# A change to a kernel

A Trainium2 kernel in Tile. Each change is traced through the code before it is run; then its result is given, and at the end why.

## The inputs

From the reference program:

~~~python
D_MODEL = 1024
BATCH = 1
SEQ = 256
DEPTH = 2
A_HEADS = 4
A_KEY_DIM = 128
A_VAL_DIM = 128
A_KEY_WIDTH = A_HEADS * A_KEY_DIM
A_WIDTH = A_HEADS * A_VAL_DIM
HGRN_CHUNK = 64
B_WIDTH = D_MODEL - A_WIDTH
B_BLOCKS = 8
B_BLOCK_DIM = B_WIDTH // B_BLOCKS
B_CONV = 4
RG_C = 8.0
C_HEADS = 16
C_HEAD_DIM = D_MODEL // C_HEADS
Q_BLOCK = 128
D_FF = 2816
FFN_CONV = 3
EPS = 1e-6
N_EVEN = (DEPTH + 1) // 2
N_ODD = DEPTH // 2
EVEN_SIZES = (A_KEY_WIDTH, A_KEY_WIDTH, A_WIDTH, A_WIDTH, B_WIDTH, B_WIDTH)
EVEN_IN = sum(EVEN_SIZES)
ODD_SIZES = (D_MODEL, D_MODEL, D_MODEL, C_HEADS)
ODD_IN = sum(ODD_SIZES)
CTX_LEN = 256
GRID_W = 64
NORM_EPS = 1e-6
HY_WIDTH = 1024
HY_SHORT = 3
HY_EMB = 33
HY_BANDS = (HY_EMB - 1) // 2
HY_HIDDEN = 64
HY_TARGET = 1e-2
HY_SHORT_DECAY_PCT = 0.3
HY_LONG_DECAY_PCT = 1.5
ATT_HEADS = 8
ATT_KV_HEADS = 2
HEAD_DIM = 128
ATT_WIDTH = ATT_HEADS * HEAD_DIM
ROPE_THETA = 10000.0
EVEN_MIX = HY_WIDTH + ATT_WIDTH
EVEN_IN_2 = sum(EVEN_SPLITS)
ML_V = 256
def setup_inputs(seed=0):
    out = dict(first_inputs(seed))
    for name, value in second_inputs(seed + 1).items():
        if name != "x":
            out[name + "_2"] = value
    return out
def setup_inputs(seed=0):
    import zlib
    import numpy as np
    out = dict(_drawn_inputs(seed))
    spreads = {}
    factors = {'hgrn_lb_logits': 8.0,
     'rg_ba': 8.0,
     'rg_bx': 8.0,
     'ffn_conv_b': 4.518,
     'b_mod_2': 2.692,
     'g_pre_2': 5.813,
     'g_post_2': 7.382,
     'e_conv_b_2': 8.0,
     'e_filt_freq_2': 8.0,
     'e_q_norm_2': 8.0,
     'e_k_norm_2': 8.0,
     'o_conv_b_2': 200.0,
     'o_head_norm_2': 139.481}
    for name, (base, spread) in spreads.items():
        noise = np.random.default_rng([zlib.crc32(name.encode()), seed]).standard_normal(out[name].shape)
        drawn = base * np.exp(spread * noise) if base else spread * noise
        out[name] = jnp.asarray(drawn.astype(out[name].dtype))
    for name, factor in factors.items():
        out[name] = (out[name] * factor).astype(out[name].dtype)
    return out
~~~

## The kernel

This version passes the check below. Parts that the changes do not touch are left out, as marked.

~~~python
from contextlib import ExitStack
import numpy as np
import concourse.bass as bass
import concourse.tile as tile
from concourse import mybir
F32 = mybir.dt.float32
F32R = mybir.dt.float32r
BF16 = mybir.dt.bfloat16
U32 = mybir.dt.uint32
ACT = mybir.ActivationFunctionType
ALU = mybir.AluOpType
AX = mybir.AxisListType
PSUM = bass.MemoryType.PSUM
P = 128
T = 256
D = 1024
EPS = 1e-6
VCOLS = [
# ... lines 19 to 21 left out
    ("gpre", 16), ("gpost", 16), ("cond", 16), ("bmod", 48), ("ecw", 72), ("ecb", 24),
    ("fb1", 1), ("ffr", 1), ("fb2", 1), ("hyb", 8), ("qn", 1), ("kn", 1),
    ("ocw", 48), ("ocb", 16), ("gateb", 1),
]
VOFF, _n = {}, 0
for _k, _c in VCOLS:
# ... lines 28 to 33 stand in the diff
    V, S, G, PE = nc.vector, nc.scalar, nc.gpsimd, nc.tensor
    cst = es.enter_context(tc.tile_pool(name="cst", bufs=1))
    class _Small:
        pools = {n: es.enter_context(tc.tile_pool(name=f"sm{n}", bufs=b)) for n, b in (("x", 6), ("c", 4))}
        cur = "x"
        def tile(self, *a, **k):
            return self.pools[self.cur].tile(*a, **k)
    sm = _Small()
    wx = es.enter_context(tc.tile_pool(name="wx", bufs=3))
    hx = es.enter_context(tc.tile_pool(name="hx", bufs=1))
    pp = es.enter_context(tc.tile_pool(name="pp", bufs=2, space=PSUM))
    def tt(o, a, b, op, eng=None):
        (eng or V).tensor_tensor(out=o, in0=a, in1=b, op=op)
    def tsc(o, a, s1, s2=None, op0=ALU.mult, op1=None, eng=None):
        if s2 is None:
            (eng or V).tensor_scalar(out=o, in0=a, scalar1=s1, scalar2=None, op0=op0)
        else:
            (eng or V).tensor_scalar(out=o, in0=a, scalar1=s1, scalar2=s2, op0=op0, op1=op1)
    def stt(o, a, s, b, op0, op1, **kw):
        V.scalar_tensor_tensor(out=o, in0=a, scalar=s, in1=b, op0=op0, op1=op1, **kw)
    def act(o, a, f, **kw):
# ... lines 55 to 60 stand in the diff
        PE.matmul(o, lhsT=l, rhs=r, start=start, stop=stop)
    def r3(o, ks):
        n = len(ks)
        for i, ((lh, ll), (rh, rl)) in enumerate(ks):
            mm(o, lh, rh, i == 0, False)
            mm(o, lh, rl, False, False)
# ... lines 67 to 74 left out
    ident = cst.tile([P, P], F32, name="ident")
# ... lines 76 to 82 left out
    def vc(name, i, n=1):
        o = VOFF[name] + i
        return vt[:, o:o + n]
    class Weights:
# ... lines 87 to 92 stand in the diff
            raw = p.tile([P, 1024], F32, name=f"{g}raw", tag=f"{g}raw", bufs=self.nraw)
            self.eng.dma_start(out=raw, in_=self.src[i])
            hi = p.tile([P, 1024], F32R, name=f"{g}hi", tag=f"{g}hi")
            lo = p.tile([P, 1024], F32R, name=f"{g}lo", tag=f"{g}lo")
            act(hi, raw, ACT.Copy)
            tt(lo, raw, f32(hi), ALU.subtract)
            return hi, lo
    def rstd(ss, n, mul):
        ms = sm.tile([P, 16], F32, name="ms")[:, 0:n]
        rs = sm.tile([P, 16], F32, name="rs")[:, 0:n]
        tsc(ms, ss, mul, EPS, ALU.mult, ALU.add)
        G.tensor_tensor(out=rs, in0=ms, in1=nhalf[:, 0:n], op=ALU.pow)
        return rs
# ... lines 106 to 112 stand in the diff
            n = xs[t] if inplace else pool.tile([P, D], F32, name=f"{tagx}xn", tag=f"{tagx}xn", bufs=2)
            tsc(n, xs[t], rs)
            xn.append(n)
        xh = hp.tile([P, 8, T], F32R, name=f"{htag}h", tag=f"{htag}h")
        xl = hp.tile([P, 8, T], F32R, name=f"{htag}l", tag=f"{htag}l")
        for j in range(4):
            pt = pp.tile([P, 2, T], F32, name="pt", tag=ps, bufs=4 if ps == "acc" else 2)
            for kk in range(2):
                for t in range(2):
# ... lines 122 to 128 stand in the diff
                    tsc(tmp[:, kk, :], pt[:, kk, :], scale(k), bias(k), ALU.mult, ALU.add)
                tt(xl[:, 2 * j:2 * j + 2, :], tmp, f32(xh[:, 2 * j:2 * j + 2, :]), ALU.subtract)
                continue
            for kk in range(2):
                k = 2 * j + kk
                sc = scale(k)
# ... lines 135 to 140 left out
    def projB(W, h, n=2, ps="mm"):
        p = pp.tile([P, 2, T], F32, name="pj", tag=ps, bufs=2)
        for m in range(n):
            hi, lo = W.next()
            r3(p[:, m, :], [((hi[:, k * P:(k + 1) * P], lo[:, k * P:(k + 1) * P]),
                             (h[0][:, k, :], h[1][:, k, :])) for k in range(8)])
        return p
    def projA(W, h, ps="mm"):
        p = pp.tile([P, 2, T], F32, name="pj", tag=ps, bufs=2)
        ws = [W.next(), W.next()]
        for t in range(2):
            r3(p[:, t, :], [((h[0][:, k, t * P:(t + 1) * P], h[1][:, k, t * P:(t + 1) * P]),
                             tuple(w[:, (k % 4) * T:(k % 4 + 1) * T] for w in ws[k // 4])) for k in range(8)])
# ... lines 154 to 183 stand in the diff
    def layer(fill_row, scale, bias, body):
        with tc.tile_pool(name="row", bufs=1, reuse_waits="tile") as pr:
            row = pr.tile([P, D], F32, name="grow")
            fill_row(row)
            h = norm_x(scale, bias)
            acc = body(h)
            with tc.tile_pool(name="pst", bufs=1, reuse_waits="tile") as pq:
# ... lines 191 to 196 left out
    def layer_hgrn(h):
        with tc.tile_pool(name="p1", bufs=1, reuse_waits="tile") as p1:
            W = Weights(A["w_e0"], wx, "x", 4, nc.sync)
# ... lines 200 to 203 left out
            mx, e = lb[:, 0], lb[:, 1:4]
# ... lines 205 to 311 left out
            mh = hx.tile([P, 8, T], F32R, name="hh", tag="hh")
# ... lines 313 to 340 left out
            for t in range(2):
# ... lines 342 to 348 left out
                sq = t4("sq", (P, 4, P), 1, "sq")
                act(sq, p, ACT.Square)
                ss = sm.tile([P, 4], F32, name="ss4")
                V.tensor_reduce(out=ss, in_=sq, axis=AX.X, op=ALU.add)
                rs = rstd(ss, 4, 1.0 / P)
# ... lines 354 to 356 left out
            for j in range(2):
                p = pp.tile([P, 2, T], F32, name="oTp", tag="acc", bufs=4)
                for m in range(2):
                    for t in range(2):
                        PE.transpose(p[:, m, t * P:(t + 1) * P], on[:, t, 2 * j + m, :], ident)
                for m in range(2):
                    i = 2 * j + m
                    act(mh[:, i, :], p[:, m, :], ACT.Identity, scale=hn2[:, i:i + 1])
                    stt(ml[:, i, :], p[:, m, :], hn2[:, i:i + 1], f32(mh[:, i, :]), ALU.mult, ALU.subtract)
# ... lines 366 to 373 stand in the diff
            Wu = Weights(A[f"w_up{l}"], wx, "x", 4, nc.sync)
            Wd = Weights(A[f"w_dn{l}"], wx, "x", 4, nc.sync)
            acc = []
            def half_(j, g):
                p = projB(Wu, h)
                c = pf.tile([P, 2, T], F32, name="hc", tag=f"hc{g}")
                for m in range(2):
                    i = 22 * g + 2 * j + m
                    act(c[:, m, :], p[:, m, :], ACT.Identity, scale=vc(f"fcw{l}", 88 + i), bias=vc(f"fcb{l}", i))
# ... lines 383 to 394 stand in the diff
                b = half_(j, 1)
                tt(a, a, b, ALU.mult)
# ... lines 397 to 406 stand in the diff
            dmask = p3.tile([P, P], BF16, name="dmask", bufs=1)
            G.dma_start(out=dmask, in_=A["cmin"])
            identb = p3.tile([P, P], BF16, name="identb", bufs=1)
            V.tensor_copy(identb, ident)
# ... lines 411 to 414 left out
            W = Weights(A["w_o1f"], wx, "x", 4, nc.sync)
            hi, lo = W.next()
            p = pp.tile([P, 2, T], F32, name="pj", tag="mm", bufs=2)
# ... lines 418 to 437 left out
            W = Weights(A["w_o1"], wx, "x", 4, nc.sync)
# ... lines 439 to 442 left out
            mh = p3.tile([P, 8, T], F32R, name="mh", bufs=1)
            ml = p3.tile([P, 8, T], F32R, name="ml", bufs=1)
            for j in range(8):
                p = projB(W, h)
                kT = p3.tile([P, T], F32, name="kT")
                qT = p3.tile([P, T], F32, name="qT")
                act(kT, p[:, 0, :], ACT.Copy)
                act(qT, p[:, 1, :], ACT.Copy, scale=0.125)
                po = pp.tile([P, 2, T], F32, name="po", tag="acc", bufs=4)
                for hh in range(2):
                    hd, r0 = 2 * j + hh, 64 * hh
                    rr = slice(r0, r0 + 64)
                    pl = pp.tile([P, 4, P], F32, name="pl", tag="acc", bufs=4)
# ... lines 456 to 462 left out
                    mx = sm.tile([P, 3], F32, name="mx")
# ... lines 464 to 467 left out
                    ex = p3.tile([P, 3, P], F32, name="ex")
                    sx = sm.tile([P, 2], F32, name="sx")
# ... lines 470 to 474 left out
                    pt = pp.tile([P, 4, P], F32, name="ptp", tag="acc", bufs=4)
                    for i in range(3):
                        PE.transpose(pt[:, i, :], ex[:, i, :], ident)
                    eT = p3.tile([P, 3, P], F32, name="eT")
                    act(eT, pt[:, 0:3, :], ACT.Copy)
                    vs = slice(hd * 64, hd * 64 + 64)
                    mm(po[rr, 0, :], v[:, 0, vs], flat(eT[:, 0:2, :]), True, False)
                    mm(po[rr, 0, P:T], v[:, 1, vs], eT[:, 2, :], False, True)
                act(mh[:, j, :], po[:, 0, :], ACT.Copy)
# ... lines 484 to 491 stand in the diff
        for n in range(6):
            p = pp.tile([P, 512], F32, name="mdp", tag="cx", bufs=2)
            i = 0
            for kp in range(4):
                hi, lo = W.next()
# ... lines 497 to 515 left out
    def gate_row(o, l, s, ps, halves=(0, 1)):
# ... lines 517 to 521 left out
    def hyena_filter():
        with tc.tile_pool(name="fp", reuse_waits="tile", bufs=1, side="right") as fp:
# ... lines 524 to 542 left out
            for b in range(4):
# ... lines 544 to 568 left out
                for nm, op in (("s", ALU.add), ("d", ALU.subtract)):
                    f_ = fp.tile([P, 2, T], F32, name="fsd")
                    tt(f_, hs[1], hs[0], op)
                    r_ = [fp.tile([P, 2, T], F32R, name=f"f{nm}{q}") for q in "hl"]
# ... lines 573 to 579 left out
    def dft(src, ty, ps="cx"):
        p = pp.tile([P, 2, T], F32, name="dfp", tag=ps, bufs=2)
        for kt in range(2):
            o = ty * T + kt * P
            r3(p[:, kt, :], [((dff[0][:, t, o:o + P], dff[1][:, t, o:o + P]), (src[0][:, t, :], src[1][:, t, :]))
                             for t in range(2)])
        return p
    class Stream:
        pass
    def conv3(st_, o, p, m, i, wname, bname, nt):
# ... lines 590 to 616 stand in the diff
                tt(b[:, t, :].rearrange("p (g w d) -> p g w d", w=2, d=32), sw,
                   s[:, t, :].rearrange("p (g w d) -> p g w d", w=2, d=32), ALU.mult)
# ... lines 619 to 625 stand in the diff
            if gain is None:
# ... lines 627 to 735 stand in the diff
            o, a, b = o[:, ::-1], a[:, ::-1], b[:, ::-1]
        V.tensor_tensor_scan(out=o, data0=a, data1=b, initial=init, op0=ALU.mult, op1=op1)
    def gates(W, h, pool, pj, tag):
        hi, lo = W.next()
        p = pp.tile([P, 2, T], F32, name="gtp", tag=pj, bufs=2)
# ... lines 741 to 749 left out
        act(u, u, ACT.Tanh, scale=0.5)
        act(u, u, ACT.Ln, scale=0.5, bias=half[0:64])
# ... lines 752 to 758 left out
    def ctx_states(h, W, pool, pj):
        B, u = gates(Weights(A["w_g"], cw, "c", 3, nc.sync), h, pool, pj, "cg")
        mx = pool.tile([64, 1], F32, name="cmx")
        V.tensor_reduce(out=mx, in_=u, axis=AX.X, op=ALU.max)
# ... lines 763 to 769 left out
        act(u, u, ACT.Exp, bias=nmx)
# ... lines 771 to 774 left out
        act(ac, p, ACT.Copy, scale=P ** -0.5)
        for hd in range(8):
# ... lines 777 to 792 left out
            pc = pp.tile([P, 2, T], F32, name="cC", tag=pj, bufs=2)
# ... lines 794 to 797 left out
            act(co, pc, ACT.Copy)
            nc.sync.dma_start(out=Cst[hd], in_=co)
            pn = pp.tile([P, 4], F32, name="cN", tag=pj, bufs=2)
            for d in range(2):
                for t in range(2):
# ... lines 803 to 839 stand in the diff
            nc.sync.dma_start(out=cap, in_=A["cap"])
            sel = l1.tile([P, 64], F32R, name="sel2")
            self_ = l1.tile([P, 64], F32, name="self2")
            nc.sync.dma_start(out=self_, in_=A["sel2"])
            V.tensor_copy(sel, self_)
            B, u = gates(Weights(A["w_g"], wx, "x", 4, nc.sync), h, l1, "mm", "lg")
# ... lines 846 to 854 left out
            for t in range(2):
                p = pp.tile([P, 3, 64], F32, name="clp", tag="cx", bufs=2)
                for i, src in enumerate((M, e[:, 0], e[:, 1])):
                    PE.transpose(p[:, i, :], src[:, t * P:(t + 1) * P], ident[0:64, 0:64])
                act(cl[:, t], p, ACT.Copy)
            us = l1.tile([P, T], F32R, name="us")
            act(us[0:64], u, ACT.Copy)
            tt(us[64:128], u, f32(us[0:64]), ALU.subtract)
# ... lines 863 to 869 stand in the diff
                for m in range(2):
                    conv3(None, qk[:, m, :], p, m, 8 * m + hd, "ocw", "ocb", 16)
                act(th, qk, ACT.Tanh, scale=0.5)
                stt(qk, th, 1.0, qk, ALU.add, ALU.mult)
                tsc(qk, qk, 0.5)
# ... lines 875 to 879 left out
                so = w2("so")
                act(so, p, ACT.Tanh, scale=0.5)
                p = projA(W, h)
                zg = w2("zg")
                act(zg, p, ACT.Tanh, scale=0.5)
                stt(zg, zg, 1.0, p, ALU.add, ALU.mult)
# ... lines 886 to 896 stand in the diff
                rsum = sm.tile([P, 2, 2], F32, name="rsum")
                for d in range(2):
                    c = 32 * d + hd
                    for t in range(2):
                        n = P if t == d else T
                        s0 = P if (d == 1 and t == 1) else 0
                        s1 = s0 + n
                        m0 = P if (d == 0 and t == 0) else 0
                        w = wt[d][:, t, s0:s1]
# ... lines 906 to 915 stand in the diff
                cs_ = lambda i: cl[:, :, i, :].rearrange("p t (d r) -> p t d r", d=2)[:, :, :, hd]
                den = sm.tile([P, 2, 2], F32, name="den")
                wi = sm.tile([P, 2, 2], F32, name="wi")
                tt(den, pn, cs_(2), ALU.mult)
# ... lines 920 to 923 left out
                V.reciprocal(out=den, in_=den)
                tt(wi, den, cs_(2), ALU.mult)
                for t in range(2):
                    a, b = wt[1 - t][:, t, :], wt[t][:, t, t * P:(t + 1) * P]
# ... lines 928 to 940 stand in the diff
                hh = w2("hh")
                ss = sm.tile([P, 2], F32, name="ss2")
                for t in range(2):
                    act(hh[:, t, :], pc[t][:, 0, :], ACT.Identity, scale=wi[:, t, 0:1])
                    stt(hh[:, t, :], pc[t][:, 1, :], wi[:, t, 1:2], hh[:, t, :], ALU.mult, ALU.add)
                tt(hh, pv, hh, ALU.add)
                stt(hh, so, 1.0, hh, ALU.add, ALU.mult)
                for t in range(2):
                    act(so[:, t, :], hh[:, t, :], ACT.Square, accum_out=ss[:, t:t + 1])
# ... lines 950 to 967 stand in the diff
    tc.cur_priority += 50000
    layer(from_dram(A["post"][1]), lambda k: vc("g1", k), None, lambda h: layer_ffn(0, h))
    p_x = tc.cur_priority
    tc.cur_priority = p_ctx
    sm.cur = "c"
    cper = es.enter_context(tc.tile_pool(name="cper", bufs=1, side="right"))
    ces = ExitStack()
    cw = ces.enter_context(tc.tile_pool(name="cw", reuse_waits="tile", bufs=2, side="right"))
    drp = es.enter_context(tc.tile_pool(name="drp", bufs=1, space=bass.MemoryType.DRAM))
    Hd = [drp.tile([P, 2, 2, T], F32, name=f"Hd{b}") for b in range(4)]
# ... lines 978 to 983 left out
    kv_ctx = (cper.tile([P, 2, T], F32, name="kTc"), cper.tile([P, 2, T], F32, name="vc"))
# ... lines 985 to 991 left out
    act(cs, c2, ACT.Tanh, scale=0.5)
# ... lines 993 to 999 left out
    for dst, nm in ((dff, "dff"), (dfi, "dfi")):
        raw = cw.tile([P, 1024], F32, name="craw", tag="craw", bufs=3)
        nc.sync.dma_start(out=raw, in_=A[nm])
        act(flat(dst[0]), raw, ACT.Copy)
        tt(flat(dst[1]), raw, f32(flat(dst[0])), ALU.subtract)
# ... lines 1005 to 1011 stand in the diff
            r = []
            for t in range(2):
                a = c4(f"xc{t}")
                nc.sync.dma_start(out=a, in_=A["ctx"][t * P:(t + 1) * P, :])
                r.append(a)
# ... lines 1017 to 1021 left out
        W = Weights(A["e_w"], cw, "c", 3, nc.sync)
        Wo = Weights(A["e_woc"], cw, "c", 3, nc.sync)
        y = [c4(f"y{t}") for t in range(2)]
        cur = []
        def mix(i, src):
            if i % 2 == 0:
                cur.clear()
                cur.extend([c0.tile([P, 4, T], F32R, name="cmh", bufs=1), c0.tile([P, 4, T], F32R, name="cml", bufs=1)])
            o = 2 * (i % 2)
            split((cur[0][:, o:o + 2, :], cur[1][:, o:o + 2, :]), src)
            if i % 2 == 1:
                for cb in range(4):
                    hi, lo = Wo.next()
                    p = pp.tile([P, 2, T], F32, name="cop", tag="cx", bufs=2)
                    for t in range(2):
                        r3(p[:, t, :], [((cur[0][:, k, t * P:(t + 1) * P], cur[1][:, k, t * P:(t + 1) * P]),
                                         (hi[:, k * T:(k + 1) * T], lo[:, k * T:(k + 1) * T])) for k in range(4)])
                    for t in range(2):
                        ys = y[t][:, cb * T:(cb + 1) * T]
                        if i == 1:
# ... lines 1042 to 1064 stand in the diff
        for t in range(2):
            if dbg and "xc" in dbg:
                nc.sync.dma_start(out=dbg["xc"][t * P:(t + 1) * P, :], in_=y[t])
        hctx = ctx_norm(y, 1)
    tc.cur_priority = p_x
    sm.cur = "x"
    layer(from_dram(A["post"][2]), lambda k: vc("g2", k), None, layer_fox)
    with tc.tile_pool(name="c1", reuse_waits="tile", bufs=1, side="right") as c1:
# ... lines 1073 to 1088 left out
def pack(I):
    o = {}
    vt = np.zeros((P, NV), np.float32)
    def col(name, vec, at=0):
# ... lines 1093 to 1115 left out
    q, f, v, g, xb, yb = (w[:, i * 512:(i + 1) * 512] for i in range(6))
# ... lines 1117 to 1133 left out
    J = {k[:-2]: v for k, v in I.items() if k.endswith("_2")}
# ... lines 1135 to 1155 left out
    tl = np.linspace(0.0, 1.0, T, dtype=f32)[:, None]
# ... lines 1157 to 1164 left out
    x0, x1, xv, gh = (_colmajor(w[:, i * D:(i + 1) * D]).reshape(4, 2, P, D) for i in range(4))
    q = _tokmajor(w[:, 4 * D:5 * D]).reshape(4, 2, P, D)
    kk, vv = _tokmajor(w[:, 5120:5376]), _tokmajor(w[:, 5376:5632])
    ga = _colmajor(w[:, 5632:]).reshape(4, 2, P, D)
    o["e_w"] = np.concatenate([kk, vv, np.concatenate([x1, xv, x0, gh], 1).reshape(32, P, D),
# ... lines 1170 to 1176 stand in the diff
    for half_, pv in enumerate((pos // 64, pos % 64)):
        a_ = pv.astype(f32)[:, None] * inv_f
        for w_ in range(2):
            sl = slice(64 * half_ + 32 * w_, 64 * half_ + 32 * w_ + 32)
            cos[:, sl] = np.cos(a_)
            sin[:, sl] = np.sin(a_) * (1 if w_ else -1)
    o["rope"] = np.stack([np.tile(c_, (1, 2)).reshape(2, P, T).transpose(1, 0, 2) for c_ in (cos, sin)])
    def partner(g_):
        return g_.reshape(2, 2, 32)[:, ::-1].reshape(P)
    o["qkg"] = np.stack([np.tile(z_, 2) for n_ in ("e_q_norm", "e_k_norm") for z_ in (J[n_][0], partner(J[n_][0]))])
# ... lines 1187 to 1207 left out
def kernel(**inputs):
# ... lines 1209 to 1212 left out
    arrays, A = {}, {}
    for name, a in pack({k: np.asarray(v) for k, v in inputs.items()}).items():
        arrays[f"in_{name}_dram"] = a
        A[name] = nc.dram_tensor(f"in_{name}_dram", a.shape, mybir.dt.from_np(a.dtype), kind="ExternalInput").ap()
# ... lines 1217 to 1221 left out
~~~

## The check

Each version is built for the chip and then run in the instruction-level simulator with its race detector on. The run must end, and the outputs must be finite and agree with the reference within bounds. A version can fail by a data race, a semaphore race, a deadlock, NaN or inf, wrong values, a read of memory that it has not written, or a refusal by the build. The simulator fills memory that was never written with NaN and refuses most reads of bytes that still belong to an earlier tile. Tile gives a tile its slot at its first write; tiles of one tag take their slots in the order in which the code first writes them, while other ready work may be reordered; a deadlock over slots is found when the kernel is built.

## Change 1, to the kernel above

~~~diff
--- before.py
+++ after.py
@@ -28,6 +28,7 @@
     VOFF[_k] = _n
     _n += _c
 NV = _n
+RINGS = {"acc": 4, "mm": 2, "cx": 2}
 def emit(tc, A, out, stop=99, dbg=None):
     nc = tc.nc
     es = ExitStack()
@@ -55,6 +56,8 @@
         S.activation(out=o, in_=a, func=f, **kw)
     def f32(a):
         return a.bitcast(F32)
+    def bank(ring, name, shape=(P, 2, T)):
+        return pp.tile(list(shape), F32, name=name, tag=ring, bufs=RINGS[ring])
     def flat(a):
         return a.rearrange("p a b -> p (a b)")
     def mm(o, l, r, start, stop):
@@ -87,6 +90,9 @@
         def __init__(self, src, pool, tag, nraw, eng):
             self.src, self.pool, self.tag, self.nraw, self.eng = src, pool, tag, nraw, eng
             self.i = 0
+        def at(self, i):
+            self.i = i
+            return self
         def next(self):
             i, p, g = self.i, self.pool, self.tag
             self.i += 1
@@ -106,7 +112,7 @@
     def norm_T(xs, pool, hp, tagx, scale, bias=None, ps="acc", htag="h", inplace=False):
         xn = []
         for t in range(2):
-            junk = pool.tile([P, D], BF16, name="junk", tag="w2")
+            junk = pool.tile([P, D], BF16, name="junk", tag="ya")
             ss = sm.tile([P, 1], F32, name="ss")
             act(junk, xs[t], ACT.Square, accum_out=ss)
             rs = rstd(ss, 1, 1.0 / D)
@@ -122,7 +128,7 @@
                     k = 2 * j + kk
                     PE.transpose(pt[:, kk, t * P:(t + 1) * P], xn[t][:, k * P:(k + 1) * P], ident)
             if bias is not None:
-                tmp = pool.tile([P, 2, T], F32, name="tmp", tag="w2")
+                tmp = pool.tile([P, 2, T], F32, name="tmp", tag="yb")
                 for kk in range(2):
                     k = 2 * j + kk
                     act(xh[:, k, :], pt[:, kk, :], ACT.Identity, scale=scale(k), bias=bias(k))
@@ -154,30 +160,35 @@
         return p
     def acc_new():
         return [[pp.tile([P, 512], F32, name=f"acc{t}{c}", tag="acc", bufs=4) for c in range(2)] for t in range(2)]
-    def down(acc, W, lh, ll, first, last):
-        hi, lo = W.next()
-        for t in range(2):
-            a, b = lh[:, t * P:(t + 1) * P], ll[:, t * P:(t + 1) * P]
-            for c in range(2):
-                wh, wl = hi[:, c * 512:(c + 1) * 512], lo[:, c * 512:(c + 1) * 512]
-                o = acc[t][c]
-                mm(o, a, wh, first, False)
-                mm(o, a, wl, False, False)
-                mm(o, b, wh, False, last)
+    def downs(acc, W, tiles, first, last):
+        n = len(tiles)
+        groups = [[i] for i in range(n)]
+        if last and n > 2:
+            groups = groups[:-3] + [[n - 3, n - 2, n - 1]]
+        for g in groups:
+            ws = [W.next() for _ in g]
+            for t in range(2):
+                for i, (hi, lo) in zip(g, ws):
+                    a, b = (z[:, t * P:(t + 1) * P] for z in tiles[i])
+                    for c in range(2):
+                        wh, wl = hi[:, c * 512:(c + 1) * 512], lo[:, c * 512:(c + 1) * 512]
+                        o = acc[t][c]
+                        mm(o, a, wh, first and i == 0, False)
+                        mm(o, a, wl, False, False)
+                        mm(o, b, wh, False, last and i == n - 1)
     def post_norm(acc, pool, grow, xs):
         for t in range(2):
             ss2 = sm.tile([P, 2], F32, name="ss2")
+            y = pool.tile([P, D], F32, name="pny", tag="pny", bufs=2)
             for c in range(2):
-                junk = pool.tile([P, D], BF16, name="xjunk", tag="xjunk", bufs=1)
-                act(junk[:, 0:512], acc[t][c], ACT.Square, accum_out=ss2[:, c:c + 1])
+                sl = slice(c * 512, (c + 1) * 512)
+                junk = pool.tile([P, 512], BF16, name="xjunk", tag="xjunk", bufs=1)
+                act(junk, acc[t][c], ACT.Square, accum_out=ss2[:, c:c + 1])
+                tt(y[:, sl], acc[t][c], grow[:, sl], ALU.mult)
             ss = sm.tile([P, 1], F32, name="ss")
             tt(ss, ss2[:, 0:1], ss2[:, 1:2], ALU.add)
             rs = rstd(ss, 1, 1.0 / D)
-            for c in range(2):
-                y = pool.tile([P, 512], F32, name="pny", tag="pny", bufs=2)
-                sl = slice(c * 512, (c + 1) * 512)
-                stt(y, acc[t][c], rs, grow[:, sl], ALU.mult, ALU.mult)
-                tt(xs[t][:, sl], xs[t][:, sl], y, ALU.add)
+            stt(xs[t], y, rs, xs[t], ALU.mult, ALU.add)
     def norm_x(scale, bias=None):
         with tc.tile_pool(name="nrm", bufs=2, reuse_waits="tile") as pn:
             return norm_T(x, pn, hx, "x", scale, bias)
@@ -366,8 +377,7 @@
             dump("oaT", f32(mh))
             W = Weights(A["w_eo0"], wx, "x", 4, nc.sync)
             acc = acc_new()
-            for i, k in enumerate((4, 5, 6, 7, 0, 1, 2, 3)):
-                down(acc, W, mh[:, k, :], ml[:, k, :], i == 0, i == 7)
+            downs(acc, W, [(mh[:, k, :], ml[:, k, :]) for k in (4, 5, 6, 7, 0, 1, 2, 3)], True, True)
             return acc
     def layer_ffn(l, h):
         with tc.tile_pool(name="pf", bufs=2, reuse_waits="tile") as pf:
@@ -383,12 +393,12 @@
                     for s in (1, 2):
                         stt(c[:, m, s:], p[:, m, :T - s], vc(f"fcw{l}", (2 - s) * 44 + i), c[:, m, s:], ALU.mult, ALU.add)
                 return c
-            def downs(j, gh, gl):
+            def back(js):
                 if not acc:
                     acc.extend(acc_new())
-                for m in range(2):
-                    down(acc, Wd, gh[:, m, :], gl[:, m, :], j == 0 and m == 0, j == 10 and m == 1)
-            prev = None
+                downs(acc, Wd, [(g_[:, m, :], l_[:, m, :]) for _, g_, l_ in js for m in range(2)],
+                      js[0][0] == 0, js[-1][0] == 10)
+            todo = []
             for j in range(11):
                 a = half_(j, 0)
                 act(a, a, ACT.Gelu_apprx_tanh)
@@ -397,10 +407,11 @@
                 gh = pf.tile([P, 2, T], F32R, name="gh")
                 gl = pf.tile([P, 2, T], F32R, name="gl")
                 split((gh, gl), a)
-                if prev:
-                    downs(*prev)
-                prev = (j, gh, gl)
-            downs(*prev)
+                if todo and j < 10:
+                    back(todo)
+                    todo = []
+                todo.append((j, gh, gl))
+            back(todo)
             return acc
     def layer_fox(h):
         with tc.tile_pool(name="p3", bufs=2, reuse_waits="tile") as p3:
@@ -484,8 +495,7 @@
                 tt(ml[:, j, :], po[:, 0, :], f32(mh[:, j, :]), ALU.subtract)
             W = Weights(A["w_oo1"], wx, "x", 4, nc.sync)
             acc = acc_new()
-            for k in range(8):
-                down(acc, W, mh[:, k, :], ml[:, k, :], k == 0, k == 7)
+            downs(acc, W, [(mh[:, k, :], ml[:, k, :]) for k in range(8)], True, True)
             return acc
     def adaln(l):
         W = Weights(A[f"w_mod{l}"], cw, "c", 3, nc.sync)
@@ -590,27 +600,22 @@
         act(o, p[:, m, :], ACT.Identity, scale=vc(wname, nt + i), bias=vc(bname, i))
         stt(o[:, 1:], p[:, m, :T - 1], vc(wname, i), o[:, 1:], ALU.mult, ALU.add)
         stt(o[:, :T - 1], p[:, m, 1:], vc(wname, 2 * nt + i), o[:, :T - 1], ALU.mult, ALU.add)
-    def gated(pool, p, name):
-        g = pool.tile([P, 2, T], F32, name=name, tag="w2")
-        act(g, p, ACT.Tanh, scale=0.5)
-        stt(g, g, 1.0, p, ALU.add, ALU.mult)
-        return g
-    def even_mixer(lat, h, W, pool, pj, pt, mix, rope=None):
-        def w2(name, dt=F32, **kw):
-            return pool.tile([P, 2, T], dt, name=name, tag="w2", **kw)
-        kT, vv = (kv_lat if lat else kv_ctx)
-        p = projA(W, h, pj)
-        sq = w2("sq")
-        act(sq, p, ACT.Square)
-        ss = sm.tile([P, 4], F32, name="ss4")
-        V.tensor_reduce(out=ss, in_=sq.rearrange("p t (h d) -> p (t h) d", h=2), axis=AX.X, op=ALU.add)
-        rs = rstd(ss, 4, 1.0 / P)
-        kn = w2("kn")
-        tt(kn.rearrange("p t (h d) -> p (t h) d", h=2), p.rearrange("p t (h d) -> p (t h) d", h=2),
-           rs[:, :, None].to_broadcast([P, 4, P]), ALU.mult)
+    def even_mixer(lat, h, W, tl, rings, mix, rope=None):
+        pj, pt, pa = rings
+        def gated(p, name):
+            g = tl(name)
+            act(g, p, ACT.Tanh, scale=0.5)
+            stt(g, g, 1.0, p, ALU.add, ALU.mult)
+            return g
+        def head_rstd(p):
+            sq = tl("sq")
+            act(sq, p, ACT.Square)
+            ss = sm.tile([P, 4], F32, name="ss4")
+            V.tensor_reduce(out=ss, in_=sq.rearrange("p t (h d) -> p (t h) d", h=2), axis=AX.X, op=ALU.add)
+            return rstd(ss, 4, 1.0 / P)
         def rotate(src, tabs):
             c, s = tabs
-            a, b = w2("ra"), w2("rb")
+            a, b = tl("ra"), tl("rb")
             tt(a, src, c, ALU.mult)
             for t in range(2):
                 sw = src[:, t, :].rearrange("p (g w d) -> p g w d", w=2, d=32)[:, :, ::-1, :]
@@ -619,7 +624,7 @@
             tt(a, a, b, ALU.add)
             return a
         def heads_T(o, src, gain):
-            p = pp.tile([P, 2, T], F32, name="hTp", tag=pt, bufs=2)
+            p = bank(pt, "hTp")
             for hh in range(2):
                 for t in range(2):
                     PE.transpose(p[:, hh, t * P:(t + 1) * P], src[:, t, hh * P:(hh + 1) * P], ident)
@@ -627,109 +632,129 @@
                 act(o, p, ACT.Copy)
             else:
                 act(o, p, ACT.Identity, scale=gain)
-        if lat:
-            kn = rotate(kn, rope[1])
-        heads_T(kT, kn, None if lat else vc("kn", 0))
-        p = projA(W, h, pj)
-        act(vv, p, ACT.Copy)
-        def hyena(b):
+        def KV():
+            kT, vv = (kv_lat if lat else kv_ctx)
+            p = projA(W.at(0), h, pj)
+            rs = head_rstd(p)
+            kn = tl("q")
+            tt(kn.rearrange("p t (h d) -> p (t h) d", h=2), p.rearrange("p t (h d) -> p (t h) d", h=2),
+               rs[:, :, None].to_broadcast([P, 4, P]), ALU.mult)
+            if lat:
+                kn = rotate(kn, rope[1])
+            heads_T(kT, kn, None if lat else vc("kn", 0))
+            p = projA(W, h, pj)
+            act(vv, p, ACT.Copy)
+        hy = [{} for _ in range(4)]
+        def conv(name, b, i):
             p = projB(W, h, 2, pj)
-            x1 = w2("x1")
+            o = tl(name)
             for m in range(2):
-                conv3(None, x1[:, m, :], p, m, 8 + 2 * b + m, "ecw", "ecb", 24)
+                conv3(None, o[:, m, :], p, m, 8 * i + 2 * b + m, "ecw", "ecb", 24)
+            return o
+        def S1(b):
+            W.at(4 + 8 * b)
+            x1 = conv("x1", b, 1)
+            g = hy[b]["g"] = conv("g", b, 2)
+            tt(g, g, x1, ALU.mult)
+        def S2(b):
+            W.at(8 + 8 * b)
+            x0 = hy[b]["x0"] = conv("x0", b, 0)
             p = projB(W, h, 2, pj)
-            g = w2("g")
+            s_ = gated(p, "sg")
+            stt(x0, s_, 0.5, x0, ALU.mult, ALU.mult)
+        def S3(b):
+            g = hy[b]["g"]
+            Hb = tl("Hb")
+            nc.sync.dma_start(out=Hb, in_=Hd[b])
+            p = bank(pt, "gTp")
             for m in range(2):
-                conv3(None, g[:, m, :], p, m, 16 + 2 * b + m, "ecw", "ecb", 24)
-            tt(g, g, x1, ALU.mult)
-            p = pp.tile([P, 2, T], F32, name="gTp", tag=pt, bufs=2)
-            for m in range(2):
                 for t in range(2):
                     PE.transpose(p[:, t, m * P:(m + 1) * P], g[:, m, t * P:(t + 1) * P], ident)
-            gT = (w2("gTh", F32R), w2("gTl", F32R))
+            gT = (tl("Yh", F32R), tl("Yl", F32R))
             act(gT[0], p, ACT.Copy)
             tt(gT[1], p, f32(gT[0]), ALU.subtract)
-            p = projB(W, h, 2, pj)
-            x0 = w2("x0")
-            for m in range(2):
-                conv3(None, x0[:, m, :], p, m, 2 * b + m, "ecw", "ecb", 24)
-            p = projB(W, h, 2, pj)
-            s_ = gated(pool, p, "sgh")
-            stt(x0, s_, 0.5, x0, ALU.mult, ALU.mult)
-            Hb = pool.tile([P, 2, 2, T], F32, name="Hb", tag="Hb", bufs=1)
-            nc.sync.dma_start(out=Hb, in_=Hd[b])
-            Y = []
+            Y = hy[b]["Y"] = []
             gc = dft(gT, 0, pt)
             gs = dft(gT, 1, pt)
             for i in range(2):
-                a, b_ = w2("ya"), w2("yb")
+                a, b_ = tl("ya"), tl("yb")
                 tt(a, gc, Hb[:, i], ALU.mult)
                 tt(b_, gs, Hb[:, 1 - i], ALU.mult)
                 tt(a, a, b_, ALU.add if i == 0 else ALU.subtract)
-                r_ = (w2("Yh", F32R), w2("Yl", F32R))
+                r_ = (tl("Yh", F32R), tl("Yl", F32R))
                 split(r_, a)
                 Y.append(r_)
-            p = pp.tile([P, 2, T], F32, name="yip", tag=pt, bufs=2)
+        def S4(b):
+            g, x0, Y = (hy[b][n] for n in ("g", "x0", "Y"))
+            p = bank(pt, "yip")
             for m in range(2):
                 ms = slice(m * P, (m + 1) * P)
                 r3(p[:, m, :], [((Y[ty][0][:, kt, ms], Y[ty][1][:, kt, ms]),
                                  (dfi[0][:, 2 * ty + kt, :], dfi[1][:, 2 * ty + kt, :]))
                                 for ty in range(2) for kt in range(2)])
-            u = w2("u")
+            u = tl("ya")
             for m in range(2):
                 i = 2 * b + m
                 act(u[:, m, :], p[:, m, :], ACT.Identity, scale=finv[:, i:i + 1])
                 stt(u[:, m, :], g[:, m, :], vc("hyb", i), u[:, m, :], ALU.mult, ALU.add)
             tt(u, u, x0, ALU.mult)
             mix(b, u)
-        def attention(j):
-            p = projA(W, h, pj)
-            sq = w2("sq")
-            act(sq, p, ACT.Square)
-            ss = sm.tile([P, 4], F32, name="ss4")
-            V.tensor_reduce(out=ss, in_=sq.rearrange("p t (h d) -> p (t h) d", h=2), axis=AX.X, op=ALU.add)
-            rs = rstd(ss, 4, 1.0 / P)
-            rq = sm.tile([P, 4], F32, name="rq")
+        at = [{} for _ in range(4)]
+        def A1(j):
+            p = projA(W.at(36 + 4 * j), h, pj)
+            rs = head_rstd(p)
+            rq = at[j]["rq"] = sm.tile([P, 4], F32, name="rq")
             tsc(rq, rs, P ** -0.5)
             if lat:
                 q = rotate(p, rope[0])
             else:
-                q = w2("q")
+                q = tl("q")
                 act(q, p, ACT.Copy)
-            qT = w2("qT")
+            qT = at[j]["qT"] = tl("qT")
             heads_T(qT, q, None if lat else vc("qn", 0))
             p = projB(W, h, 2, pj)
-            ga = gated(pool, p, "sga")
+            at[j]["ga"] = gated(p, "ga")
+        def A2(j, ring=None):
+            r = ring or pa
+            rq, qT, ga = (at[j][n] for n in ("rq", "qT", "ga"))
             kvh = j // 2
             keys = [(kv_lat, 0), (kv_lat, 1), (kv_ctx, 0), (kv_ctx, 1)] if lat else [(kv_ctx, 0), (kv_ctx, 1)]
             nk = len(keys)
-            po = pp.tile([P, 2, T], F32, name="pov", tag="acc" if lat else pj, bufs=4 if lat else 2)
+            groups = [[0], [1]] if lat else [[0, 1]]
+            eTs = []
             for hh in range(2):
-                eT = pool.tile([P, nk, T], F32, name="eT", tag="eT", bufs=2 if lat else 1)
-                for t in range(2):
-                    pl = pp.tile([P, 4, P], F32, name="plg", tag="acc" if lat else pj, bufs=4 if lat else 2)
-                    for i in range(nk // 2):
-                        mm(flat(pl[:, 2 * i:2 * i + 2, :]), qT[:, hh, t * P:(t + 1) * P], keys[2 * i][0][0][:, kvh, :], True, True)
-                    mx = sm.tile([P, 1], F32, name="amx")
-                    nb = sm.tile([P, 1], F32, name="anb")
-                    V.tensor_reduce(out=mx, in_=flat(pl[:, 0:nk, :]), axis=AX.X, op=ALU.max)
-                    rc = rq[:, 2 * t + hh:2 * t + hh + 1]
-                    stt(nb, mx, -1.0, rc, ALU.mult, ALU.mult)
-                    ex = pool.tile([P, nk, P], F32, name="ex", tag="ex", bufs=2)
-                    sx = sm.tile([P, 1], F32, name="asx")
-                    act(flat(ex), flat(pl[:, 0:nk, :]), ACT.Exp, scale=rc, bias=nb, accum_out=sx)
+                eT = tl("eT")
+                eTs.append(eT)
+                for ts in groups:
+                    n = len(ts)
+                    pl = bank(r, "plg", (P, n, nk * P))
+                    for x_, t in enumerate(ts):
+                        for i in range(nk // 2):
+                            mm(pl[:, x_, i * T:(i + 1) * T], qT[:, hh, t * P:(t + 1) * P], keys[2 * i][0][0][:, kvh, :], True, True)
+                    mx = sm.tile([P, 2], F32, name="amx")[:, 0:n]
+                    sx = sm.tile([P, 2], F32, name="asx")[:, 0:n]
+                    V.tensor_reduce(out=mx, in_=pl, axis=AX.X, op=ALU.max, negate=True)
+                    ex = tl("ex")
+                    for x_, t in enumerate(ts):
+                        rc = rq[:, 2 * t + hh:2 * t + hh + 1]
+                        tt(mx[:, x_:x_ + 1], mx[:, x_:x_ + 1], rc, ALU.mult)
+                        act(ex[:, x_, :], pl[:, x_, :], ACT.Exp, scale=rc, bias=mx[:, x_:x_ + 1], accum_out=sx[:, x_:x_ + 1])
                     V.reciprocal(out=sx, in_=sx)
-                    tsc(flat(ex), flat(ex), sx)
-                    pe = pp.tile([P, 4, P], F32, name="ptt", tag="acc" if lat else pj, bufs=4 if lat else 2)
-                    for i in range(nk):
-                        PE.transpose(pe[:, i, :], ex[:, i, :], ident)
-                    act(eT[:, :, t * P:(t + 1) * P], pe[:, 0:nk, :], ACT.Copy)
+                    for x_ in range(n):
+                        tsc(ex[:, x_, :], ex[:, x_, :], sx[:, x_:x_ + 1])
+                    pe = bank(r, "ptt", (P, nk, n * P))
+                    for x_ in range(n):
+                        for i in range(nk):
+                            PE.transpose(pe[:, i, x_ * P:(x_ + 1) * P], ex[:, x_, i * P:(i + 1) * P], ident)
+                    act(eT[:, :, ts[0] * P:(ts[-1] + 1) * P], pe, ACT.Copy)
+            po = bank(r, "pov")
+            for hh in range(2):
                 for i, (kv, kt) in enumerate(keys):
-                    mm(po[:, hh, :], kv[1][:, kt, kvh * P:(kvh + 1) * P], eT[:, i, :], i == 0, i == nk - 1)
-            u = w2("uo")
+                    mm(po[:, hh, :], kv[1][:, kt, kvh * P:(kvh + 1) * P], eTs[hh][:, i, :], i == 0, i == nk - 1)
+            u = tl("uo")
             stt(u, ga, 0.5, po, ALU.mult, ALU.mult)
             mix(4 + j, u)
-        return hyena, attention
+        return KV, S1, S2, S3, S4, A1, A2
     kv_lat = []
     def scan(o, a, b, init, op1, rev=False):
         if rev:
@@ -803,37 +828,55 @@
                     mm(pn[:, d:d + 1], ak[:, d, t, :], ones1, t == 0, t == 1)
             act(Nst[:, hd], pn[:, 0:2], ACT.Copy)
     def lat_even(h):
-        with tc.tile_pool(name="l0", bufs=10, reuse_waits="tile") as l0:
-            kv_lat.extend((l0.tile([P, 2, T], F32, name="kTl", bufs=1), l0.tile([P, 2, T], F32, name="vl", bufs=1)))
+        with tc.tile_pool(name="l0", bufs=1, reuse_waits="tile") as l0:
+            bufs = {"x1": 2, "g": 3, "x0": 2, "sg": 1, "Yh": 2, "Yl": 2, "ya": 2, "yb": 2, "q": 1, "ra": 1,
+                    "rb": 1, "qT": 2, "ga": 2, "uo": 1, "Hb": 1, "eT": 2, "ex": 2}
+            def tl(name, dt=F32):
+                shape = {"Hb": [P, 2, 2, T], "eT": [P, 4, T], "ex": [P, 1, 512]}.get(name, [P, 2, T])
+                tag = {"sq": "sg"}.get(name, name)
+                return l0.tile(shape, dt, name=name, tag=tag, bufs=bufs[tag])
+            kv_lat.extend((l0.tile([P, 2, T], F32, name="kTl"), l0.tile([P, 2, T], F32, name="vl")))
             tabs = []
-            gr = l0.tile([P, 4, T], F32, name="gain", bufs=1)
-            nc.sync.dma_start(out=gr, in_=A["qkg"].partition_broadcast(P))
+            gr = tl("Hb")
+            nc.sync.dma_start(out=gr.rearrange("p a b t -> p (a b) t"), in_=A["qkg"].partition_broadcast(P))
             for i in range(2):
                 r_ = []
                 for q in range(2):
-                    t_ = l0.tile([P, 2, T], F32, name=f"rope{i}{q}", bufs=1)
+                    t_ = l0.tile([P, 2, T], F32, name=f"rope{i}{q}")
                     nc.sync.dma_start(out=t_, in_=A["rope"][q])
-                    tt(t_, t_, gr[:, None, 2 * i + q, :].to_broadcast([P, 2, T]), ALU.mult)
+                    tt(t_, t_, gr[:, i, q:q + 1, :].to_broadcast([P, 2, T]), ALU.mult)
                     r_.append(t_)
                 tabs.append(r_)
-            mh = l0.tile([P, 16, T], F32R, name="mh", bufs=1)
-            ml = l0.tile([P, 16, T], F32R, name="ml", bufs=1)
+            mh = l0.tile([P, 16, T], F32R, name="mh")
+            ml = l0.tile([P, 16, T], F32R, name="ml")
             def mix(i, src):
                 split((mh[:, 2 * i:2 * i + 2, :], ml[:, 2 * i:2 * i + 2, :]), src)
-            hy, at = even_mixer(True, h, Weights(A["e_w"], wx, "x", 4, nc.sync), l0, "mm", "cx", mix, tabs)
-            for b in range(4):
-                hy(b)
-            for j in range(4):
-                at(j)
+            KV, S1, S2, S3, S4, A1, A2 = even_mixer(True, h, Weights(A["e_w"], wx, "x", 4, nc.sync), tl,
+                                                    ("mm", "cx", "acc"), mix, tabs)
+            KV()
+            S1(0)
+            A1(0)
+            S2(0)
+            for i in range(1, 4):
+                S1(i)
+                S3(i - 1)
+                A1(i)
+                A2(i - 1)
+                S2(i)
+                S4(i - 1)
             Wo = Weights(A["e_wo"], wx, "x", 4, nc.sync)
+            S3(3)
             acc = acc_new()
-            for k in range(16):
-                down(acc, Wo, mh[:, k, :], ml[:, k, :], k == 0, k == 15)
+            ks = [0, 1, 2, 3, 4, 5, 8, 9, 10, 11, 12, 13, 6, 7, 14, 15]
+            tiles = [(mh[:, k, :], ml[:, k, :]) for k in ks]
+            A2(3, "mm")
+            S4(3)
+            downs(acc, Wo, tiles, True, True)
             return acc
     def lat_odd(h):
         with tc.tile_pool(name="l1", bufs=1, reuse_waits="tile") as l1:
-            def w2(name, shape=(P, 2, T), dt=F32):
-                return l1.tile(list(shape), dt, name=name, tag="w2", bufs=12)
+            def w2(name):
+                return l1.tile([P, 2, T], F32, name=name, tag=name, bufs=1 if name in ("th", "aT", "hh") else 2)
             hn = l1.tile([P, 2048], F32, name="hn")
             nc.sync.dma_start(out=hn, in_=A["hn"].partition_broadcast(P))
             cap = l1.tile([P, 2, T], F32, name="cap")
@@ -863,7 +906,7 @@
             mh = l1.tile([P, 16, T], F32R, name="mh")
             ml = l1.tile([P, 16, T], F32R, name="ml")
             W = Weights(A["o_wl"], wx, "x", 4, nc.sync)
-            def head(hd):
+            def proj(hd):
                 p = projB(W, h)
                 qk = w2("qk")
                 th = w2("th")
@@ -886,11 +929,13 @@
                 stt(zg, zg, 0.25, hn[:, None, hd * T:(hd + 1) * T].to_broadcast([P, 2, T]), ALU.mult, ALU.mult)
                 Cs = l1.tile([P, 2, T], F32, name="Cs", tag="Cs", bufs=2)
                 nc.sync.dma_start(out=Cs, in_=Cst[hd])
-                pu = pp.tile([P, 2, T], F32, name="pu", tag="cx", bufs=2)
+                return q, k, v, so, zg, Cs
+            def mixer(hd, ring, q, k, v, so, zg, Cs):
+                pu = bank("cx", "pu")
                 for d in range(2):
                     c = 32 * d + hd
                     mm(pu[:, d, :], sel[:, c:c + 1].to_broadcast([P, P]), us, True, True)
-                ps_ = pp.tile([P, 2, T], F32, name="ps", tag="cx", bufs=2)
+                ps_ = bank("cx", "ps")
                 for t in range(2):
                     mm(ps_[:, t, :], q[:, t * P:(t + 1) * P], k, True, True)
                 wt = [w2("wt0"), w2("wt1")]
@@ -906,10 +951,10 @@
                         stt(w, pu[:, d, s0:s1], cl[:, t, 0, c:c + 1], cap[:, d, m0:m0 + n], ALU.subtract, ALU.min)
                         act(w, w, ACT.Exp)
                         stt(w, ps_[:, t, s0:s1], P ** -0.5, w, ALU.mult, ALU.mult, accum_out=rsum[:, t, d:d + 1])
-                pn = pp.tile([P, 2, 2], F32, name="pn", tag="mm", bufs=2)
+                pn = bank("cx", "pn", (P, 2, 2))
                 pc = []
                 for t in range(2):
-                    pc_ = pp.tile([P, 2, T], F32, name="pc", tag="acc", bufs=4)
+                    pc_ = bank(ring, "pc")
                     mm(flat(pc_), q[:, t * P:(t + 1) * P], flat(Cs), True, True)
                     mm(pn[:, t, :], q[:, t * P:(t + 1) * P], Nst[:, hd], True, True)
                     pc.append(pc_)
@@ -928,13 +973,13 @@
                     tsc(a, a, den[:, t, 1 - t:2 - t])
                     a = a[:, t * P:(t + 1) * P]
                     stt(a, b, den[:, t, t:t + 1], a, ALU.mult, ALU.add)
-                pa = pp.tile([P, 2, T], F32, name="pa", tag="acc", bufs=4)
+                pa = bank(ring, "pa")
                 for t in range(2):
                     for s_ in range(2):
                         PE.transpose(pa[:, s_, t * P:(t + 1) * P], wt[1 - t][:, t, s_ * P:(s_ + 1) * P], ident)
                 aT = w2("aT")
                 act(aT, pa, ACT.Copy)
-                pv = pp.tile([P, 2, T], F32, name="pv", tag="acc", bufs=4)
+                pv = bank(ring, "pv")
                 for t in range(2):
                     for s_ in range(2):
                         mm(pv[:, t, :], aT[:, s_, t * P:(t + 1) * P], v[:, s_, :], s_ == 0, s_ == 1)
@@ -950,18 +995,21 @@
                 rs = rstd(ss, 2, 0.25 / T)
                 for t in range(2):
                     stt(hh[:, t, :], hh[:, t, :], rs[:, t:t + 1], zg[:, t, :], ALU.mult, ALU.mult)
-                po = pp.tile([P, 2, T], F32, name="pho", tag="acc", bufs=4)
+                po = bank(ring, "pho")
                 for f in range(2):
                     for t in range(2):
                         PE.transpose(po[:, f, t * P:(t + 1) * P], hh[:, t, f * P:(f + 1) * P], ident)
                 act(mh[:, 2 * hd:2 * hd + 2, :], po, ACT.Copy)
                 tt(ml[:, 2 * hd:2 * hd + 2, :], po, f32(mh[:, 2 * hd:2 * hd + 2, :]), ALU.subtract)
+            prev = proj(0)
             for hd in range(8):
-                head(hd)
-            Wo = Weights(A["o_wo"], wx, "x", 4, nc.sync)
-            acc = acc_new()
-            for k in range(16):
-                down(acc, Wo, mh[:, k, :], ml[:, k, :], k == 0, k == 15)
+                cur = proj(hd + 1) if hd < 7 else None
+                if hd == 7:
+                    Wo = Weights(A["o_wo"], wx, "x", 4, nc.sync)
+                    acc = acc_new()
+                mixer(hd, "acc" if hd < 7 else "mm", *prev)
+                prev = cur
+            downs(acc, Wo, [(mh[:, k, :], ml[:, k, :]) for k in range(16)], True, True)
             return acc
     layer(from_dram(A["post"][0]), lambda k: vc("g0", k), None, layer_hgrn)
     p_ctx = tc.cur_priority
@@ -1005,7 +1053,7 @@
     hyena_filter()
     adaln(1)
     hc = ces.enter_context(tc.tile_pool(name="hc", reuse_waits="tile", bufs=1, side="right"))
-    with tc.tile_pool(name="c0", reuse_waits="tile", bufs=10, side="right") as c0:
+    with tc.tile_pool(name="c0", reuse_waits="tile", bufs=1, side="right") as c0:
         def c4(name):
             return c0.tile([P, D], F32, name=name, tag="c4", bufs=2)
         def load_ctx():
@@ -1042,23 +1090,43 @@
                             act(ys, p[:, t, :], ACT.Copy)
                         else:
                             tt(ys, p[:, t, :], ys, ALU.add)
-        hy, at = even_mixer(False, h, W, c0, "cx", "cx", mix)
-        for b in range(4):
-            hy(b)
-        for j in range(4):
-            at(j)
+        tags = {"x1": ("x1", 1), "sg": ("x1", 1), "sq": ("x1", 1), "uo": ("x1", 1), "g": ("g", 2), "qT": ("g", 2),
+                "x0": ("x0", 2), "ga": ("x0", 2), "ya": ("ya", 1), "yb": ("yb", 1), "q": ("yb", 1),
+                "Yh": ("Yh", 2), "Yl": ("Yl", 2), "eT": ("Yh", 2), "ex": ("Yl", 2), "Hb": ("Hb", 1)}
+        def tl(name, dt=F32):
+            tag, n = tags[name]
+            return c0.tile([P, 2, 2, T] if name == "Hb" else [P, 2, T], dt, name=name, tag=tag, bufs=n)
+        KV, S1, S2, S3, S4, A1, A2 = even_mixer(False, h, W, tl, ("cx", "cx", "cx"), mix)
+        KV()
+        S1(0)
+        S2(0)
+        for b in range(1, 4):
+            S1(b)
+            S3(b - 1)
+            S2(b)
+            S4(b - 1)
+        A1(0)
+        S3(3)
+        A1(1)
+        S4(3)
+        A2(0)
+        A1(2)
+        A2(1)
+        A1(3)
+        A2(2)
+        A2(3)
         rs = []
         for t in range(2):
-            junk = c0.tile([P, D], BF16, name="junk", tag="w2")
+            junk = c0.tile([P, D], BF16, name="junk", tag="ya")
             ss = sm.tile([P, 1], F32, name="ss")
             act(junk, y[t], ACT.Square, accum_out=ss)
             rs.append(rstd(ss, 1, 1.0 / D))
         for c in range(2):
             cs = slice(c * 512, (c + 1) * 512)
-            gr = c0.tile([P, 512], F32, name="gr", tag="w2")
+            gr = c0.tile([P, 512], F32, name="gr", tag="x1")
             gate_row(gr, 0, 1, "cx", (c,))
             for t in range(2):
-                xs = c0.tile([P, 512], F32, name="xcs", tag="w2")
+                xs = c0.tile([P, 512], F32, name="xcs", tag="g", bufs=2)
                 nc.sync.dma_start(out=xs, in_=A["ctx"][t * P:(t + 1) * P, cs])
                 stt(y[t][:, cs], y[t][:, cs], rs[t], gr, ALU.mult, ALU.mult)
                 tt(y[t][:, cs], y[t][:, cs], xs, ALU.add)
@@ -1170,7 +1238,7 @@
                                np.concatenate([q, ga], 1).reshape(16, P, D)])
     w = J["e_w_out"][0]
     o["e_woc"] = w.reshape(4, 4, P, 4, T).transpose(0, 3, 2, 1, 4).reshape(16, P, D)
-    o["e_wo"] = w.reshape(16, P, D)
+    o["e_wo"] = w.reshape(16, P, D)[[0, 1, 2, 3, 4, 5, 8, 9, 10, 11, 12, 13, 6, 7, 14, 15]]
     pos = np.arange(T)
     inv_f = (10000.0 ** (-np.arange(32, dtype=f32) / 32)).astype(f32)
     cos, sin = np.zeros((T, P), f32), np.zeros((T, P), f32)
~~~

### Trace

1. Hunks in order.
- `RINGS` and `bank`: PSUM tiles by tag, `acc` 4, `mm` 2, `cx` 2.
- `Weights.at`: sets the weight index.
- `norm_T`: junk goes to tag `ya`, tmp to `yb`.
- `downs` replaces `down`; the last three weight tiles form one group.
- `post_norm`: `pny` becomes [P, D], with two buffers.
- hgrn, ffn and fox call `downs`; the ffn defers its pairs through `todo`.
- `even_mixer`: split into KV, S1 to S4, A1, A2, with tiles from `tl`.
- `lat_even`: a buffer count per tag and a new order.
- `lat_odd`: `proj` runs one head ahead of `mixer`; head 7 uses ring `mm`.
- Context mixer in `c0`: shared tags and a new order.
- `e_wo` rows permuted.

2. `downs`. For n = 8 the groups are [0]..[4] and [5, 6, 7]. The last one holds three hi and three lo tiles, and `wx` has `bufs=3`. `start` is `first and i == 0`, once per accumulator, and stop falls on i = n-1. Each `acc[t][c]` is [P, 512] fp32, one whole 2 KiB bank, so a start clears no other group's bits. This closes.

3. FFN loop. j = 0 appends; j = 1 runs `back` on pair 0 with first true; j = 9 runs it on pair 8. At j = 10 the test `j < 10` is false, so todo = [9, 10]: two gh and two gl tiles, matching the pool's `bufs=2`. The final call has n = 4, groups [0] and [1, 2, 3], first false, last true. The order of Wd is unchanged.

4. `post_norm`. y = acc * grow, then `stt(xs[t], y, rs, xs[t], ...)` gives x + y*rs, the same algebra as before. ScalarE's Square and VectorE's multiply read one bank; the Trainium skill's PSUM page counts even read against read on one bank and quadrant as a collision, and Tile orders same-bank pairs of two engines within a tensor. No fault there.

5. Weight indices. KV reads 0..3. S1(b) starts at 4+8b for x1 and xv, S2(b) at 8+8b for x0 and gh; the pack concatenates `[x1, xv, x0, gh]`, eight tiles per block. A1(j) starts at 36+4j, for q and ga. The last is 48..51, from 4 + 32 + 16 = 52 tiles. The `e_wo` permutation equals `ks`, while `e_woc` uses the unpermuted w. All agree.

6. Attention shapes. For lat, pl is [P, 1, 512], ex [P, 1, 512] and eT [P, 4, T]. For ctx, pl is [P, 2, 256] and pe [P, 2, 256]. Each PSUM tile is 2 KiB. The maximum is negated, then multiplied by rc, which equals the former `nb`. Correct.

7. `lat_even` slots. g has three buffers; x0, qT, ga, Yh and Yl have two. At i = 2, g1 and g2 are live. qT2 is written by A1(2) while qT1 awaits A2(1): two. In S3, gT takes one Yh, Y[0] the other, and Y[1] takes gT's after both `dft` calls. A2(3, "mm") leaves the acc ring free for `acc_new`. No cycle appears.

8. `lat_odd` head 7. The two pc tiles hold both `mm` slots, and pa is a third. Can pc be freed before pa? Its readers are the hh act and stt, which need wi, from pn, cl and rsum, and not pa. The scheduler can place those first; pa then takes a slot. On the printed lines this is tight, yet not a cycle.

9. Context loop slots. Tag g (2 slots) serves `g` and `qT`; tag x0 (2 slots) serves `x0` and `ga`. S1(0) and S1(1) fill g; S4(0) precedes S1(2). S2 with x0 behaves likewise. At the loop's end S4(2) has freed g2 and x0_2, leaving g3 and x0_3 live.

10. Context tail: `A1(0)`, `S3(3)`, `A1(1)`, `S4(3)`, `A2(0)`. A1(0) puts qT0 in the free g slot and ga0 in the free x0 slot; A2(0) is their last reader. Now g holds {g3, qT0} and x0 holds {x0_3, ga0}. A1(1) needs a third of each. Which release comes first? qT1 takes g3's slot, and g3 is last read in S4(3) by `stt(u[:, m, :], g[:, m, :], ...)`. ga1 takes x0_3's slot, last read in S4(3) by `tt(u, u, x0, ALU.mult)`.

11. Can S4(3) be moved ahead of A1(1)'s blocked writes, as in step 8? S4(3) needs `p = bank(pt, "yip")`, and here the rings are `("cx", "cx", "cx")` with two slots. The code's cx order from A1(1) is: projA's pj, `hTp`, projB's pj, then yip. The projA tile is freed after its Square and its copy to q (tags x1 and yb, both free after S3(3)). hTp is written by transposes; its only reader, `act(o, p, ACT.Identity, scale=gain)`, writes qT1, which has no slot, so hTp stays. projB's pj takes the other cx slot; its readers in `gated` begin with the write of ga1, which has no slot either. Both cx slots are held.

12. yip is first written after these two in the same tag, so it gets no slot. The ring is closed: yip waits for hTp or pj, those wait for qT1 and ga1, and those wait for S4(3), which waits for yip. Could qT0 or ga0 free a slot instead? A2(0) uses ring cx for plg, after yip in tag order, so it is behind the same block. Other work on cx cannot free these two tiles.

13. Remaining places. `norm_T` in c0 takes ya and yb with the pool's default of one buffer, matching `tags`. The final junk, gr and xcs use ya, x1 and g with counts 1, 1 and 2; the order there is harmless. A space total cannot be formed from the printed lines.

14. Weighing. The arithmetic, indices and accumulation flags hold. The slot cycle at the context mixer's `A1(1)` before `S4(3)` needs no particular timing: three live tiles on two-slot tags g and x0, with the freeing stage behind a two-slot PSUM ring. The forecast is a deadlock over slots, found when the kernel is built.

Verdict before the run: it deadlocks (chance of passing: 5 in 100).

### Result

The version deadlocked.

~~~text
DeadlockException: Deadlock detected!
Tile qT_6339 (needed by I-6345, InstActivation from kernel.py::56) is waiting for a slot of tag 'g' of pool 'c0' (bufs=2); all of that tag's slots are held by g_5836, qT_6140.
Tile yip_6410 (needed by I-6411, InstMatmult from kernel.py::64) is waiting for a slot of tag 'cx' of pool 'pp' (bufs=2); all of that tag's slots are held by hTp_6340, pj_6346.
Tile ga_6407 (needed by I-6408, InstActivation from kernel.py::56) is waiting for a slot of tag 'x0' of pool 'c0' (bufs=2); all of that tag's slots are held by ga_6208, x0_5960.
Tile chi_6511 (needed by I-6513, InstActivation from kernel.py::56) is waiting for a slot of tag 'chi' (without tag= or offset=, a tile's tag is its name) of pool 'cw' (bufs=2); all of that tag's slots are held by chi_6445, chi_6478.
Tile craw_6635 (needed by I-6636, InstDMACopy from kernel.py::100) is waiting for a slot of tag 'craw' (without tag= or offset=, a tile's tag is its name) of pool 'cw' (bufs=3); all of that tag's slots are held by craw_6509, craw_6542, craw_6629.
Tile pj_7630 (needed by I-7643, InstMatmult from kernel.py::64) is waiting for a slot of tag 'mm' of pool 'pp' (bufs=2); all of that tag's slots are held by pj_7524, pj_7568.
Tile xhi_7701 (needed by I-7703, InstActivation from kernel.py::56) is waiting for a slot of tag 'xhi' (without tag= or offset=, a tile's tag is its name) of pool 'wx' (bufs=3); all of that tag's slots are held by xhi_7633, xhi_7639, xhi_7695.
Tile xraw_7849 (needed by I-7850, InstDMACopy from kernel.py::100) is waiting for a slot of tag 'xraw' (without tag= or offset=, a tile's tag is its name) of pool 'wx' (bufs=4); all of that tag's slots are held by xraw_7699, xraw_7755, xraw_7761, xraw_7819.
If the tiles on a line above must be live at the same time, raise bufs= for their tag or give some of them another tag.
  line 1286, in kernel: with _tile.TileContext(nc) as tc:
~~~

## Trying a fix

Steps 10 to 12 found it. In the context tail, qT_6339 waits on `g` (g_5836, qT_6140), ga_6407 on `x0` (ga_6208, x0_5960), and yip_6410 on `cx` (hTp_6340, pj_6346). The repair must run `S4(3)` before `A1(1)`. The `chi`, `craw`, `mm`, `xhi` and `xraw` lines are likely followers.

~~~diff
--- before.py
+++ after.py
@@ -1108,6 +1108,6 @@
         A1(0)
         S3(3)
+        S4(3)
         A1(1)
-        S4(3)
         A2(0)
         A1(2)
~~~

With `S4(3)` first, yip precedes the blocked `cx` tiles; g3 and x0_3 then free the slots that qT1 and ga1 take. Later stages alternate, so each two-slot tag holds at most two live tiles, and `mix` still runs 0 to 7, matching `Wo`. No tile grows. The main risk is a fault the deadlock hid: left-out users of `cx`, the SBUF total, or the latent mixers, whose printed slot counts close. Chance of passing: 77 in 100.

The patched version passed the check.

The run confirms that `S4(3)` ahead of `A1(1)` cures the fault for the check; the patched version was not run on a chip. "The repair must run `S4(3)` before `A1(1)`" is too strong: a third slot for `g` or for `x0` would also break this cycle, space permitting, since `yip` needs only one of `hTp` and `pj` to be freed; that was not run. "likely followers" guessed at left-out lines; those waits went with the cycle. Given up is only `A1(1)` placed ahead of `S4(3)`.

## Why change 1 failed

The deciding rule comes from the check's statement: a tile gets its slot at its first write, and tiles of one tag are first written in code order, so the stage that would free a slot cannot take a PSUM bank ahead of earlier tiles of its tag. Before the change, `hy(b)` and `at(j)` each ran to their `mix` before the next began, and their own tiles in `c0`, except `Hb`, `eT` and `ex`, shared tag `w2` with the pool's ten buffers.

On a chip. The build stops while the instructions are being ordered, so no program exists and nothing reaches a chip.

The trace in hindsight. Steps 10 to 12 decided it, and they hold. Step 13 is right about the tags it names: junk on `ya` and tmp on `yb` give no `bufs` and so take the pool's one buffer; that `norm_T` is called on `c0` cannot be read off, since the calling lines are left out. Step 9 holds: "S4(0) precedes S1(2)" is right, since the b = 1 trip ends with `S4(0)`. The doubt of step 8, head 7 on ring `mm`, is settled for the build by the patched version, which keeps those lines.

To carry over. When several tiles are folded onto one tag with few slots, count the live ones at every phase of the new order, and check whether the phase that frees a slot itself needs a slot of another tag, such as a PSUM ring, whose holders wait for that slot.
